# A change to a kernel

A Trainium2 kernel in raw Bass. Each change is traced through the code before it is run; then its result is given, and at the end why.

## The inputs

From the reference program:

~~~python
D_MODEL = 1024
BATCH = 1
SEQ = 256
DEPTH = 2
MEM_LEN = 256
N_EVEN = (DEPTH + 1) // 2
N_ODD = DEPTH // 2
EPS = 1e-6
NEG_BIG = -1e30
TINY = 1e-30
HGRN_HEADS = 4
HGRN_DK = 128
HGRN_DV = 128
HGRN_WIDTH = HGRN_HEADS * HGRN_DK
HGRN_CHUNK = 64
CONV_CH = D_MODEL - HGRN_WIDTH
CONV_WIDTH = 31
EVEN_IN = 4 * HGRN_WIDTH + 2 * CONV_CH
DA_HEADS = 8
DA_HEAD_DIM = 64
DA_VDIM = 2 * DA_HEAD_DIM
ODD_IN = 3 * DA_HEADS * 2 * DA_HEAD_DIM
Q_BLOCK = 128
REL_BUCKETS = 32
REL_MAX_DIST = 128
XA_HEADS = 4
XA_HEAD_DIM = D_MODEL // XA_HEADS
N_GROUPS = 4
EXPERTS_PER_GROUP = 4
N_EXPERTS = N_GROUPS * EXPERTS_PER_GROUP
TOP_K = 2
EXPERT_FF = 512
kernel_name = "hybrid_hgrn2_conv_diffattn_hmoe"
_drawn_inputs = setup_inputs
def setup_inputs(seed: int = 0) -> dict:
    key = jax.random.key(seed)
    ks = iter(jax.random.split(key, 40))
    nrm = lambda shape, scale: jax.random.normal(next(ks), shape, jnp.float32) * scale
    gain = lambda shape: 1.0 + nrm(shape, 0.05)
    D = D_MODEL
    return {
        "x": nrm((BATCH, SEQ, D), 1.0),
        "mem": nrm((BATCH, MEM_LEN, D), 1.0),
        "rel_bias": nrm((REL_BUCKETS, DA_HEADS), 0.5),
        "mem_norm_g": gain((D,)),
        "final_norm_g": gain((D,)),
        "hgrn_lb": nrm((N_EVEN, HGRN_WIDTH), 0.5),
        "norm_mix_g": gain((DEPTH, D)),
        "norm_xattn_g": gain((DEPTH, D)),
        "norm_ffn_g": gain((DEPTH, D)),
        "even_w_in": nrm((N_EVEN, D, EVEN_IN), D ** -0.5),
        "even_w_out": nrm((N_EVEN, HGRN_HEADS * HGRN_DV + CONV_CH, D), (HGRN_HEADS * HGRN_DV + CONV_CH) ** -0.5),
        "hgrn_norm_g": gain((N_EVEN, HGRN_DV)),
        "conv_dw": nrm((N_EVEN, CONV_WIDTH, CONV_CH), CONV_WIDTH ** -0.5),
        "conv_db": nrm((N_EVEN, CONV_CH), 0.02),
        "conv_ln_g": gain((N_EVEN, CONV_CH)),
        "conv_ln_b": nrm((N_EVEN, CONV_CH), 0.02),
        "odd_w_qkv": nrm((N_ODD, D, ODD_IN), D ** -0.5),
        "odd_w_out": nrm((N_ODD, DA_HEADS * DA_VDIM, D), (DA_HEADS * DA_VDIM) ** -0.5),
        "lam_q1": nrm((N_ODD, DA_HEAD_DIM), 0.1),
        "lam_k1": nrm((N_ODD, DA_HEAD_DIM), 0.1),
        "lam_q2": nrm((N_ODD, DA_HEAD_DIM), 0.1),
        "lam_k2": nrm((N_ODD, DA_HEAD_DIM), 0.1),
        "subln_g": gain((N_ODD, DA_VDIM)),
        "xa_wq": nrm((DEPTH, D, D), D ** -0.5),
        "xa_wkv": nrm((DEPTH, D, 2 * D), D ** -0.5),
        "xa_wo": nrm((DEPTH, D, D), D ** -0.5),
        "moe_w_grp": nrm((DEPTH, D, N_GROUPS), D ** -0.5),
        "moe_b_grp": nrm((DEPTH, N_GROUPS), 0.01),
        "moe_w_exp": nrm((DEPTH, D, N_EXPERTS), D ** -0.5),
        "moe_b_exp": nrm((DEPTH, N_EXPERTS), 0.01),
        "moe_w1": nrm((DEPTH, N_EXPERTS, D, EXPERT_FF), D ** -0.5),
        "moe_w3": nrm((DEPTH, N_EXPERTS, D, EXPERT_FF), D ** -0.5),
        "moe_w2": nrm((DEPTH, N_EXPERTS, EXPERT_FF, D), EXPERT_FF ** -0.5),
    }
def setup_inputs(seed=0):
    import zlib
    import numpy as np
    out = dict(_drawn_inputs(seed))
    spreads = {}
    factors = {'moe_b_grp': 3.312, 'moe_b_exp': 8.0}
    for name, (base, spread) in spreads.items():
        noise = np.random.default_rng([zlib.crc32(name.encode()), seed]).standard_normal(out[name].shape)
        drawn = base * np.exp(spread * noise) if base else spread * noise
        out[name] = __import__('jax').numpy.asarray(drawn.astype(out[name].dtype))
    for name, factor in factors.items():
        out[name] = (out[name] * factor).astype(out[name].dtype)
    return out
~~~

## The kernel

This version passes the check below. Parts that the changes do not touch are left out, as marked.

~~~python
import math
from contextlib import ExitStack
import numpy as np
import concourse.bass as bass
from concourse import mybir
F32 = mybir.dt.float32
I32 = mybir.dt.int32
R32 = mybir.dt.float32r
ALU = mybir.AluOpType
ACT = mybir.ActivationFunctionType
AX = mybir.AxisListType
P = 128
D, S, M = 1024, 256, 256
KD = D // P
TB = S // P
DEPTH = 2
EPS = 1e-6
# ... lines 18 to 28 left out
HH = 4
# ... lines 30 to 33 left out
RELS = 32
LEVELS = 7
# ... lines 36 to 46 left out
MIXC = (LEVELS + 1) * P + HH * CONVW
EARLY = 256 + DH + BW
def t5_onehot():
    rel = 2 * P - 1 - np.arange(BW)
    n = np.maximum(rel, 0)
    half = RELS // 2
    nf = np.maximum(n, 1).astype(np.float32)
    large = half + (np.log(nf / half) / np.float32(math.log(128 / half)) * half).astype(np.int32)
    bucket = np.where(n < half, n, np.clip(large, 0, RELS - 1))
# ... lines 56 to 60 left out
def shape_constants():
# ... lines 62 to 68 left out
    for lev in range(1, LEVELS + 1):
# ... lines 70 to 74 left out
class Own:
# ... lines 76 to 79 left out
    def inc(self, ins, sem):
        self.n[sem.name] = self.n.get(sem.name, 0) + 1
        ins.then_inc(sem, 1)
        self.last = (sem, self.value(sem))
    def wait(self, back=0):
        self.eng.wait_ge(self.last[0], self.last[1] - back)
# ... lines 86 to 93 left out
def build(nc, a, out):
    ctx = ExitStack()
    with ctx:
# ... lines 97 to 106 left out
        xs = sb("xs", [P, TB, D])
# ... lines 108 to 126 left out
        masks = mixc[:, 0:(LEVELS + 1) * P].rearrange("p (l t) -> p l t", t=P)
        dwT = mixc[:, (LEVELS + 1) * P:].rearrange("p (c j) -> p c j", j=CONVW)
# ... lines 129 to 132 left out
        bn, mv, crt, crs = st[:, 104:116], st[:, 116:120], st[:, 120:122], st[:, 122:124]
# ... lines 134 to 137 left out
        cve = st[:, 138:140]
# ... lines 139 to 155 left out
        qh = carve(3072, [1024])
# ... lines 157 to 159 left out
        upad = carve(7168, [HH, PAD + S])
        cacc = carve(8312, [HH, S])
# ... lines 162 to 166 left out
        scoresT = xs[:, 0, :].rearrange("p (a b) -> p a b", b=P)
        crossT = carve(0, [HH, P])
        oh = carve(9336, [TB, 512])
        ohsq = carve(11384, [TB, 512])
        cnorm = carve(10360, [TB, 512])
        csilu = carve(11384, [HH, S])
# ... lines 173 to 206 left out
        r16 = [carve(7036 + 32 * i, [TB, NE]) for i in range(8)]
        r1 = [carve(7292 + 2 * i, [TB, 1]) for i in range(10)]
        gate = carve(7312, [TB, NE])
        rank = carve(7344, [TB, NE + 2])
        nx = carve(7382, [NE])
        cumx = carve(7414, [NE + 1])
        zeros = carve(7432, [512])
        fgain = carve(7944, [D])
        spare = [nc.alloc_sbuf_tensor_at("spare", [P, UNIT], F32, offset=offsets["kmem"])[:, :],
                 carve(8968, [UNIT])]
        def bank(b):
            return ps[:, b, :]
        def pair(pj):
            b = 2 * (pj % 2)
            return ps[:, b:b + 2, :]
        landed = [sem(f"landed{i}") for i in range(SLOTS)]
        spare_in = [sem(f"spare{i}_in") for i in range(2)]
        names = """x_in mem_in small_in mixc_in early_in t5_stored t5_in
            fgain_in out_done piece_hi piece_lo piece_used hi_ready lo_ready b_ready kt_zero kt_ready proj_done proj_read_act proj_read_dve act_step dve_step upad_zero
            t5_row t5_read t5_turned t5_ready lb_zero lb_exp lam_dot lam_exp
            sq_act ms_ready rt_ready rs_ready xs_act xs_dve tr_done cs_ready hT_act hT_dve x_new
            f_ready ln_ready k_ready conv_done arg_ready exp_ready lev_ready
            lev_done lev_read cross_done cross_read o_done o_read o_sq oms_ready ort_ready on_ready
            ot_done ct_done cv_ready cr_ready cn_ready cb_done
            xsc_done xmax_ready xexp_ready xp_ready xpt_done xpt_read xo_done
            dsc_done dsc_read dmax_ready dexp_ready da_ready dat_done dat_read do_done do_read
            rl_done rexp_in rexp_ready member_ready rank_done table_ready
            psel_ready g_done hsel_used hsel_ready h_done sil_ready hid_ready t_done hturn_ready pturn_ready scatter_done y_done ysb_ready
            expert_done w13_free y_out
            xp xg xh xH xsil xhid xT xt xY xy xdone xstep""".split()
        q = {n: sem(n) for n in names}
        (x_in, mem_in, small_in, mixc_in, early_in, t5_stored, t5_in,
         fgain_in, out_done, piece_hi, piece_lo, piece_used, hi_ready, lo_ready, b_ready, kt_zero, kt_ready, proj_done, proj_read_act, proj_read_dve, act_step, dve_step, upad_zero,
         t5_row, t5_read, t5_turned, t5_ready, lb_zero, lb_exp, lam_dot, lam_exp,
         sq_act, ms_ready, rt_ready, rs_ready, xs_act, xs_dve, tr_done, cs_ready, hT_act, hT_dve, x_new,
         f_ready, ln_ready, k_ready, conv_done, arg_ready, exp_ready, lev_ready,
         lev_done, lev_read, cross_done, cross_read, o_done, o_read, o_sq, oms_ready, ort_ready, on_ready,
         ot_done, ct_done, cv_ready, cr_ready, cn_ready, cb_done,
         xsc_done, xmax_ready, xexp_ready, xp_ready, xpt_done, xpt_read, xo_done,
         dsc_done, dsc_read, dmax_ready, dexp_ready, da_ready, dat_done, dat_read, do_done, do_read,
         rl_done, rexp_in, rexp_ready, member_ready, rank_done, table_ready,
         psel_ready, g_done, hsel_used, hsel_ready, h_done, sil_ready, hid_ready, t_done, hturn_ready, pturn_ready, scatter_done, y_done, ysb_ready,
         expert_done, w13_free, y_out,
         xp, xg, xh, xH, xsil, xhid, xT, xt, xY, xy, xdone, xstep) = (q[n] for n in names)
        XSTEPS = 4
        def col_unit(w, c, by_row):
            v = w.rearrange("(p k) n -> p k n", k=KD) if by_row else w.rearrange("(k p) n -> p k n", p=P)
            return v[:, :, c * 512:(c + 1) * 512]
        def proj_source(L, u):
            if u < 6:
                if L == 0:
                    return col_unit(a["even_w_in"][0], (5, 4, 1, 0, 2, 3)[u], True)
                return col_unit(a["odd_w_qkv"][0], u, True)
            if u < 10:
                return col_unit(a["xa_wkv"][L], u - 6, True)
            if u < 12:
                return col_unit((a["even_w_out"] if L == 0 else a["odd_w_out"])[0], u - 10, False)
            if u < 14:
                return col_unit(a["xa_wq"][L], u - 12, True)
# ... lines 266 to 304 left out
            return split_at(L, u) * KD + k, hi[:, k % PIECES, :], lo[:, k % PIECES, :]
        def wait_piece_used(eng, L, u, k):
            n, k = split_at(L, u), k - PIECES
            if k < 0:
                n, k = n - 1, k + KD
            if n < 0:
                return
            if k == KD - 1:
                L_, i_ = divmod(n, len(SPLIT))
                eng.wait_ge(proj_done, L_ * PROJ + SPLIT[i_] + 1)
            else:
                eng.wait_ge(piece_used, n * (KD - 1) + k + 1)
        def turn_lo(L, t_):
            return hTlo[t_] if L == 0 and t_ in (T_MIX, T_OUT) else hTlo[2]
        def norm_turn(n):
            return {N_MIX0: (0, T_MIX), N_XA0: (0, T_XA), N_MIX1: (1, T_MIX), N_XA1: (1, T_XA)}.get(n)
        def plain_turns(n):
            return sum(norm_turn(m) is None for m in range(n + 1))
        def halves(b_, lev):
# ... lines 324 to 330 stand in the diff
            sp.dma_start(x[:, :, :], a["x"][0].rearrange("(b p) d -> p b d", p=P)).then_inc(x_in, 16)
            sp.wait_ge(small_in, 16)
            for L in range(DEPTH):
                for u in range(PROJ):
                    if u >= SLOTS:
                        sp.wait_ge(proj_done, L * PROJ + u - SLOTS + 1)
                    elif L > 0:
                        e = NE - 2 + u // EU
                        if u % EU == EU - 1:
                            sp.wait_ge(expert_done, (L - 1) * EX_DONE + e + 2)
                        else:
                            sp.wait_ge(w13_free, (L - 1) * NE + e + 1)
                    s_ = slot(L, u)
                    sp.dma_start(ring[:, s_, :].rearrange("p (k n) -> p k n", k=KD),
                                 proj_source(L, u)).then_inc(landed[s_], 16)
                    if (L, u) == (0, 0):
                        sp.dma_start(norm_buffers(N_MEM)[0], a["mem"][0].rearrange("(b p) d -> p b d", p=P)
                                     ).then_inc(mem_in, 16)
                        sp.dma_start(mixc[:, :], a["mixc"]).then_inc(mixc_in, 16)
                def load_expert(e, j, r):
                    s_ = slot(L, PROJ + EU * j + r)
                    if r < 2:
                        w = a["moe_w1" if r == 0 else "moe_w3"][L]
                        dst, done = (ring[:, s_, :], landed[s_]) if type(e) is not int or e != EXTRA else (spare[r], spare_in[r])
# ... lines 355 to 393 left out
        def _(pool):
# ... lines 395 to 411 left out
            def weigh_k(lev):
# ... lines 413 to 416 left out
                else:
                    pool.wait_ge(lev_done, lev - 1)
                g_.tensor_tensor(halves(Kt[lev % 2], lev)[0], halves(kh, lev)[0], halves(Ebuf[lev % 2], lev)[0],
                                 ALU.mult).then_inc(kt_ready, 1)
            for L in range(DEPTH):
                for u in SPLIT:
# ... lines 423 to 427 left out
                    if (L, u) == (0, 5):
                        for lev in range(1, LEVELS + 2):
# ... lines 430 to 432 left out
                        weigh_k(LEVELS + 1)
        @block.scalar
        def _(act):
# ... lines 436 to 439 left out
            def t5_rows():
                act.wait_ge(t5_row, 1)
                own.inc(s.activation(t5stage, bank(2)[0:DH, 0:BW], ACT.Copy), t5_read)
                own.wait()
                act.dma_start(bias_dram.ap(), t5stage).then_inc(t5_stored, 16)
            def constants():
                act.wait_ge(lb_zero, 1)
                own.inc(s.activation(lbe, lbz, ACT.Exp), lb_exp)
                act.wait_ge(lam_dot, 2)
                own.inc(s.activation(lamexp, lam2, ACT.Exp), lam_exp)
            def norm(n):
                src, dst, _ = norm_buffers(n)
                if n > N_MEM:
                    own.inc(s.activation(tbl, ones[:, 0:1], ACT.Sqrt), act_step)
# ... lines 454 to 456 left out
                own.inc(s.activation(rt, ms, ACT.Sqrt), rt_ready)
# ... lines 458 to 460 left out
            def split(L, u, half):
                for k in range(4 * half, 4 * half + 4):
                    n, hi, _ = piece(L, u, k)
                    if k == 0:
                        act.wait_ge(landed[slot(L, u)], arrival(L, u))
                    wait_piece_used(act, L, u, k)
                    own.inc(s.activation(hi, ring[:, slot(L, u), k * 512:(k + 1) * 512], ACT.Copy), piece_hi)
            def turn_hi(src, b, scale=1.0):
                own.inc(s.activation(hThi[:, 2 * b:2 * b + 2, :], src, ACT.Copy, scale=scale), hi_ready)
            def norm_T(n):
                if norm_turn(n) is not None:
# ... lines 472 to 480 left out
                    own.inc(s.activation(norm_buffers(n)[2][:, k, :], bank(4 + k // 2)[:, (k % 2) * S:(k % 2 + 1) * S],
                                         ACT.Copy, scale=gains[:, n, k:k + 1]), hT_act)
            def read_unit(L, u, dst, func=ACT.Copy):
                act.wait_ge(proj_done, L * PROJ + u + 1)
                own.inc(s.activation(dst, pair(L * PROJ + u), func), proj_read_act)
            def read_unit_T(L, u, dst, func=ACT.Copy):
                act.wait_ge(proj_done, L * PROJ + u + 1)
                own.inc(s.activation(dst, pair(L * PROJ + u).rearrange("p a (f t) -> p (a f) t", f=2), func),
                        proj_read_act)
            def flat(v):
                return v.rearrange("p (a b) -> p a b", a=2)
            def mixer0():
                def level_exp(lev):
                    act.wait_ge(arg_ready, 2 * lev)
                    own.inc(s.activation(Ebuf[lev % 2], Ebuf[lev % 2], ACT.Exp), exp_ready)
                split(0, 0, 1)
                split(0, 1, 0)
                read_unit(0, 0, flat(cacc[:, :, :].rearrange("p a b -> p (a b)")), ACT.Sigmoid)
                norm_T(N_MEM)
                split(0, 1, 1)
                act.wait_ge(tr_done, 4 * (N_MEM + 1))
                split(0, 2, 0)
                read_unit_T(0, 1, upad[:, :, PAD:])
                constants()
                split(0, 2, 1)
# ... lines 506 to 516 stand in the diff
                split(0, 5, 1)
                level_exp(1)
                level_exp(2)
                read_unit(0, 5, gh[:, :, :], ACT.Sigmoid)
                level_exp(3)
                read_unit_T(0, 6, kmem[:, 0:4, :])
                level_exp(4)
                level_exp(5)
                read_unit_T(0, 7, kmem[:, 4:8, :])
                level_exp(6)
                level_exp(7)
                read_unit(0, 8, vmem[:, :, 0:512])
                level_exp(8)
                act.wait_ge(o_done, 1)
                own.inc(s.activation(oh[:, :, :], ps[:, 4:6, :], ACT.Copy), o_read)
                own.wait()
                own.inc(s.activation(ohsq[:, :, :], oh[:, :, :], ACT.Square), o_sq)
# ... lines 534 to 545 stand in the diff
                    own.inc(s.activation(csilu[:, c, :], bank(4 + c // 2)[:, (c % 2) * S:(c % 2 + 1) * S], ACT.Silu,
                                         bias=vecs[:, R_LNB + c:R_LNB + c + 1],
                                         scale=vecs[:, R_LNG + c:R_LNG + c + 1]), cs_ready)
                for b in range(2):
                    act.wait_ge(cs_ready, 2 * b + 2)
                    turn_hi(csilu[:, 2 * b:2 * b + 2, :], 2 + b)
                out_units(0)
            def out_units(L):
                split(L, 10, 1)
                split(L, 11, 0)
                split(L, 11, 1)
                split(L, 12, 0)
            def read_memory(u):
                if u < 8:
                    read_unit_T(1, u, kmem[:, 4 * (u - 6):4 * (u - 5), :])
                else:
                    read_unit(1, u, vmem[:, :, 512 * (u - 8):512 * (u - 7)])
            def mixer1():
                act.wait_ge(t5_stored, 16)
                act.dma_start(biasrev, bass.AP(bias_dram, 0, [[1, P], [BW, DH], [1, 2 * P]])).then_inc(t5_in, 16)
                for u in range(4):
                    split(1, u, 1)
                    split(1, u + 1, 0)
# ... lines 569 to 574 left out
                split(1, 4, 1)
                split(1, 5, 0)
                read_unit(1, 4, vd[:, :, 0:512])
                split(1, 5, 1)
                read_unit(1, 5, vd[:, :, 512:1024])
# ... lines 580 to 600 left out
                split(1, 10, 0)
                act.wait_ge(do_read, DH)
                own.inc(s.activation(odsq, od[:, :, :], ACT.Square), o_sq)
                read_memory(9)
                act.wait_ge(oms_ready, 2)
                own.inc(s.activation(ort, oms, ACT.Sqrt), ort_ready)
# ... lines 607 to 610 left out
            def cross_attention(L):
                split(L, 12, 1)
                split(L, 13, 0)
                read_unit_T(L, 12, qx[:, 0:4, :])
                split(L, 13, 1)
# ... lines 616 to 627 left out
                split(L, 14, 0)
# ... lines 629 to 631 left out
                split(L, 14, 1)
                split(L, 15, 0)
                split(L, 15, 1)
            def moe(L):
# ... lines 636 to 644 left out
                with act.Fori(0, NE // 2) as it:
                    own.enter(it, per)
                    for j in range(2):
                        act.wait_ge(h_done, it * 2 + (L * NE + j + 1))
                        own.inc(s.activation(sil, bank(4)[:, 0:S], ACT.Silu), sil_ready)
# ... lines 650 to 653 left out
                        with act.If(x1 > x0):
                            with act.Fori(x0, x1) as X:
                                act.wait_ge(xH, X + 1)
                                s.activation(silx, bank(4)[:, 0:S], ACT.Silu).then_inc(xsil, 1)
# ... lines 658 to 660 left out
                if L + 1 < DEPTH:
                    split(L + 1, 0, 0)
            norm(N_MIX0)
            norm_T(N_MIX0)
            split(0, 0, 0)
# ... lines 666 to 683 left out
        def _(dve):
            v = nc.vector
            own = Own(dve)
            def step(ins, sem_=None):
                own.inc(ins, dve_step if sem_ is None else sem_)
                own.wait()
            def constants():
                lbv = vecs[:, R_LB:R_LB + 4]
                dve.wait_ge(small_in, 16)
                step(v.tensor_tensor(lbz, lbv, lbv, ALU.subtract), lb_zero)
                dve.wait_ge(early_in, 16)
                for i in range(2):
                    own.inc(v.tensor_tensor_reduce(lamrow[:, 2 * i, :], lamrow[:, 2 * i, :], lamrow[:, 2 * i + 1, :],
                                                   1.0, 0.0, ALU.mult, ALU.add, lam2[:, i:i + 1]), lam_dot)
                dve.wait_ge(lb_exp, 1)
                step(v.reciprocal(lbr, lbe))
                step(v.tensor_tensor(lbp, lbe, lbr, ALU.mult))
                step(v.tensor_tensor(lb, lbp, lbp, ALU.subtract))
                step(v.tensor_scalar(oml, lb, -1.0, 1.0, ALU.mult, ALU.add))
                step(v.tensor_scalar(sub, vecs[:, R_SUB:R_SUB + 1], 1.0 - LAM_INIT, None, ALU.mult))
                dve.wait_ge(lam_exp, 1)
                step(v.tensor_tensor(lamd, lamexp[:, 1:2], lamexp[:, 0:1], ALU.subtract))
                step(v.memset(lamv[:, 0:2], 1.0))
                for i in range(2):
                    step(v.tensor_scalar(lamv[:, 2 + i:3 + i], lamd, LAM_INIT, None, ALU.subtract))
            def norm(n):
                src, dst, _ = norm_buffers(n)
                wait_source(dve, n, 1)
                step(v.tensor_tensor_reduce(dst[:, 1, :], src[:, 1, :], src[:, 1, :], 1.0, 0.0, ALU.mult, ALU.add,
                                            ss[:, 1:2]))
                dve.wait_ge(sq_act, n + 1)
                own.inc(v.tensor_scalar(ms, ss, 1.0 / D, EPS, ALU.mult, ALU.add), ms_ready)
# ... lines 716 to 718 left out
            def turn_lo_part(L, t_, b, src, gain=None, waits=True):
                if waits:
                    dve.wait_ge(hi_ready, 4 * (4 * L + t_) + b + 1)
                for k in range(2):
                    lo, hi = turn_lo(L, t_)[:, 2 * b + k, :], hThi[:, 2 * b + k, :].bitcast(F32)
                    done = lo_ready if k else dve_step
                    if gain is None:
                        own.inc(v.tensor_tensor(lo, src[:, k * S:(k + 1) * S], hi, ALU.subtract), done)
                    else:
                        own.inc(v.scalar_tensor_tensor(out=lo, in0=src[:, k * S:(k + 1) * S], scalar=gain(k), in1=hi,
                                                       op0=ALU.mult, op1=ALU.subtract), done)
            def norm_T(n):
                if norm_turn(n) is not None:
                    for b in range(4):
                        turn_lo_part(*norm_turn(n), b, bank(4 + b), lambda k: gains[:, n, 2 * b + k:2 * b + k + 1])
                    return
                for k in range(4, 8):
                    if k % 2 == 0:
                        dve.wait_ge(tr_done, 4 * n + k // 2 + 1)
                    own.inc(v.tensor_scalar(norm_buffers(n)[2][:, k, :], bank(4 + k // 2)[:, (k % 2) * S:(k % 2 + 1) * S],
                                            gains[:, n, k:k + 1], None, ALU.mult), hT_dve)
                own.wait()
            def add_unit(L, u):
# ... lines 742 to 752 stand in the diff
                wait_read(dve, 0, 2)
                for h in range(HH):
                    own.inc(v.tensor_scalar(fgate[:, h * S:(h + 1) * S], fgate[:, h * S:(h + 1) * S],
                                            oml[:, h:h + 1], lb[:, h:h + 1], ALU.mult, ALU.add), dve_step)
                own.wait()
                step(v.tensor_scalar(lntmp, fgate, 1e-30, LN_SPLIT, ALU.max, ALU.mult))
                own.inc(v.tensor_scalar(logf, fgate, 1.0 / LN_SPLIT, None, ALU.max), dve_step)
                step(v.tensor_scalar(lntmp, lntmp, 1.0, None, ALU.min), f_ready)
                own.inc(v.tensor_scalar(kh, fgate, -1.0, 1.0, ALU.mult, ALU.add), k_ready)
                step(v.memset(scanmask, 1.0))
                step(v.memset(scanmask.rearrange("p (a b) -> p a b", b=P)[:, :, 0:1], 0.0))
                dve.wait_ge(ln_ready, 1)
                step(v.tensor_tensor(logf, logf, lntmp, ALU.add))
                step(v.tensor_tensor_scan(bcum, scanmask, logf, 0.0, ALU.mult, ALU.add), b_ready)
            def mixer0():
                def mul(lev):
                    dve.wait_ge(exp_ready, lev)
                    if lev == 1:
                        wait_read(dve, 0, 3)
                        dve.wait_ge(proj_done, 6)
                        for b_ in Qt:
                            own.inc(v.memset(b_, 0.0), dve_step)
                        own.wait()
                    step(v.tensor_tensor(halves(Qt[lev % 2], lev)[1], halves(qh, lev)[1], halves(Ebuf[lev % 2], lev)[1],
                                         ALU.mult), lev_ready)
                def take(lev):
                    b_ = 4 + 2 * (lev % 2)
                    src = ps[:, b_:b_ + 2, :].rearrange("p a (n t) -> p (a n) t", t=P)
                    mk = masks[:, lev:lev + 1, :].to_broadcast([P, 8, P])
                    dve.wait_ge(lev_done, lev + 1)
                    if lev == 0:
                        step(v.tensor_tensor(scoresT, src, mk, ALU.mult), lev_read)
                    else:
                        t_ = lntmp.rearrange("p (n t) -> p n t", t=P)
                        step(v.tensor_tensor(t_, src, mk, ALU.mult), lev_read)
                        step(v.tensor_tensor(scoresT, scoresT, t_, ALU.add))
                taps = iter(range(CONVW))
                def tap():
                    j = next(taps, None)
                    if j is None:
                        return
                    for c in range(HH):
                        w = dwT[:, c, j:j + 1]
                        if j == 0:
                            ins = v.tensor_scalar(cacc[:, c, :], upad[:, c, 0:S], w, vecs[:, R_DB + c:R_DB + c + 1],
                                                  ALU.mult, ALU.add)
                        else:
                            ins = v.scalar_tensor_tensor(out=cacc[:, c, :], in0=upad[:, c, j:j + S], scalar=w,
                                                         in1=cacc[:, c, :], op0=ALU.mult, op1=ALU.add)
                        own.inc(ins, conv_done if j == CONVW - 1 else dve_step)
                    own.wait()
                constants()
                dve.wait_ge(t5_stored, 16)
                for b_ in Kt:
                    own.inc(v.memset(b_, 0.0), kt_zero)
                wait_read(dve, 0, 1)
                step(v.tensor_tensor(upad[:, :, PAD:], upad[:, :, PAD:], cacc[:, :, :], ALU.mult))
                dve.wait_ge(upad_zero, 1)
                dve.wait_ge(mixc_in, 16)
                for _ in range(TAPS_BEFORE):
                    tap()
                forget()
                for _ in range(TAPS_AFTER):
                    tap()
                mul(1)
                for lev in range(3, LEVELS + 2):
                    take(lev - 3)
                    mul(lev - 1)
                    for _ in range(TAPS_PER_LEVEL):
# ... lines 822 to 844 stand in the diff
                    own.inc(v.tensor_scalar(cnorm[:, b_, :], bank(4 + b_), mv[:, 2 * b_:2 * b_ + 1], crs[:, b_:b_ + 1],
                                            ALU.subtract, ALU.mult), cn_ready)
                for b_ in range(2):
                    turn_lo_part(0, T_OUT, b_, bank(6 + b_), lambda k: vecs[:, R_HG:R_HG + 1])
                for b_ in range(2):
                    turn_lo_part(0, T_OUT, 2 + b_, csilu[:, 2 * b_:2 * b_ + 2, :].rearrange("p a b -> p (a b)"))
                add_unit(0, 10)
                add_unit(0, 11)
            def mixer1():
                def front(j):
                    hp, i = j // 2, j % 2
                    nk = P * (i + 1)
                    dve.wait_ge(dsc_done, j + 1)
                    sc = ps[:, 4:6, :].rearrange("p m (h k) -> p m h k", h=2)
                    for m in range(2):
                        step(v.tensor_tensor(sD[i][:, m, :, 0:nk], sc[:, m, :, 0:nk],
                                             biasd[:, 2 * hp:2 * hp + 2, 2 * P - nk:2 * P], ALU.add), dsc_read)
                    own.inc(v.tensor_reduce(dmx[:, 4 * i:4 * i + 4].rearrange("p (m h) -> p m h", m=2),
                                            sD[i][:, :, :, 0:nk], AX.X, ALU.max, negate=True), dmax_ready)
                def back(j):
# ... lines 865 to 870 left out
                    own.inc(v.tensor_tensor(sD[i][:, 1, :, 0:nk], sD[i][:, 1, :, 0:nk],
                                            rc[:, 2:4].unsqueeze(2).to_broadcast([P, 2, nk]), ALU.mult), dve_step)
                    own.wait()
                    for h in range(2):
                        own.inc(v.scalar_tensor_tensor(out=sD[i][:, 0, h, 0:nk], in0=sD[i][:, 0, h, 0:nk],
                                                       scalar=rc[:, h:h + 1], in1=sD[i][:, 1, h, 0:nk],
                                                       op0=ALU.mult, op1=ALU.add), da_ready)
# ... lines 878 to 885 left out
                own.wait()
                head_norm(od, odsq, DH, 2)
                for b_ in range(TB):
                    o_ = od[:, b_, :].rearrange("p (h c) -> p h c", c=P)
                    own.inc(v.tensor_tensor(o_, o_, ors[:, 8 * b_:8 * b_ + 8].unsqueeze(2).to_broadcast([P, 8, P]),
                                            ALU.mult), on_ready)
# ... lines 892 to 911 left out
            def moe(L):
                n = N_FFN0 if L == 0 else N_FFN1
                norm_T(n)
                own.inc(v.memset(zeros, 0.0), dve_step)
                for b_ in (*pturn, ysb[0]):
                    own.inc(v.memset(b_, 0.0), dve_step)
                own.inc(v.memset(ysb[1], 0.0), ysb_ready)
                own.inc(v.memset(rank[:, :, NE:], -1.0), dve_step)
# ... lines 920 to 923 left out
                def build_psel(e):
                    for b_ in range(TB):
                        for j in range(2):
                            last = b_ == TB - 1 and j == 1
                            own.inc(v.tensor_scalar(psel[:, b_, j * CAP:(j + 1) * CAP], iota[:, 0:CAP],
                                                    at(rank, b_, e + j), None, ALU.is_equal),
                                    psel_ready if last else dve_step)
# ... lines 931 to 936 left out
                step(v.tensor_tensor(lg, ps[:, 0:TB, 0:NG + NE],
                                     rbias[L].unsqueeze(1).to_broadcast([P, TB, NG + NE]), ALU.add))
# ... lines 939 to 944 left out
                step(v.tensor_tensor(r16[0].rearrange("p b (g e) -> p b g e", g=NG), e16.rearrange("p b (g e) -> p b g e", g=NG),
                                     r4[2].unsqueeze(3).to_broadcast([P, TB, NG, EPG]), ALU.add))
# ... lines 947 to 951 left out
                step(v.scalar_tensor_tensor(out=r16[4], in0=r16[3], scalar=-2 * BIG, in1=r16[0], op0=ALU.mult, op1=ALU.add))
# ... lines 953 to 958 left out
                step(v.tensor_tensor(r16[1], r16[3], r16[5], ALU.add), member_ready)
                dve.wait_ge(rexp_ready, 2 * L + 2)
                step(v.tensor_reduce(r1[2], r4[1], AX.X, ALU.add))
                step(v.reciprocal(r1[3], r1[2]))
                step(v.tensor_scalar(r1[9], r1[8], 1.0, None, ALU.add))
# ... lines 964 to 968 left out
                step(v.tensor_tensor(gate, r16[6], r16[7], ALU.add))
                dve.wait_ge(rank_done, L + 1)
                rk = rank[:, :, 0:NE]
                step(v.tensor_scalar(rk, bank(5)[:, 0:TB * NE].rearrange("p (b e) -> p b e", b=TB), 1.0, None, ALU.add))
# ... lines 973 to 977 left out
                step(v.tensor_tensor(cnt, r16[1][:, 0, :], r16[1][:, 1, :], ALU.add))
                step(v.tensor_scalar(nx, cnt, float(CAP), None, ALU.is_gt))
                for i in range(2, S // CAP):
                    step(v.tensor_scalar(cumx[:, 0:NE], cnt, float(CAP * i), None, ALU.is_gt))
                    step(v.tensor_tensor(nx, nx, cumx[:, 0:NE], ALU.add))
                step(v.tensor_copy(cumx[:, 0:1], xcarry))
                step(v.tensor_tensor_scan(cumx[:, 1:NE + 1], ones[:, 0:NE], nx, xcarry, ALU.mult, ALU.add))
                step(v.tensor_copy(xcarry, cumx[:, NE:NE + 1]))
                step(v.tensor_copy(xtab[:, :], cumx), table_ready)
                def build_pgate(e, o):
                    for b_ in range(TB):
                        for j in range(2):
                            at_ = (j ^ o) * CAP
                            own.inc(v.tensor_scalar(pgate[o][:, b_, at_:at_ + CAP], iota[:, 0:CAP], at(rank, b_, e + j),
                                                    at(gate, b_, e + j), ALU.is_equal, ALU.mult), dve_step)
                def take_gather(half, g, at_=6):
                    dve.wait_ge(g_done, g)
                    own.inc(v.tensor_tensor(hsel[:, 4 * half:4 * half + 4, :], bank(at_).rearrange("p (k t) -> p k t", t=P),
                                            gains[:, n, 4 * half:4 * half + 4].unsqueeze(2).to_broadcast([P, 4, P]),
# ... lines 997 to 1000 left out
                own.wait()
                per = {dve_step: 3 + 8, psel_ready: 1, hid_ready: 2, hturn_ready: 2, pturn_ready: 2, hsel_ready: 2}
# ... lines 1003 to 1026 left out
                for b_ in range(TB):
                    own.inc(v.tensor_tensor(x[:, b_, :].rearrange("p (c n) -> p c n", c=2),
                                            x[:, b_, :].rearrange("p (c n) -> p c n", c=2),
                                            ps[:, 2 * b_:2 * b_ + 2, :], ALU.add), x_new)
                own.wait()
            def further(e, n):
                x0, x1 = rounds(v, e)
                with dve.If(x1 > x0):
                    with dve.Fori(x0, x1) as X:
                        own.wait()
# ... lines 1037 to 1079 left out
        def _(pe):
# ... lines 1081 to 1106 left out
            def split_unit(L, u, t_, transposed, first=False):
# ... lines 1108 to 1111 left out
                h_lo = turn_lo(L, t_)
                for k in range(KD):
                    n, w_hi, w_lo = piece(L, u, k)
                    if first and k % 2 == 0:
                        pe.wait_ge(lo_ready, 4 * (4 * L + t_) + k // 2 + 1)
# ... lines 1117 to 1126 left out
            def unit(L, u, src, transposed, part=None):
# ... lines 1128 to 1133 left out
                if transposed:
                    for f in range(4) if part is None else (2 * part, 2 * part + 1):
# ... lines 1136 to 1138 left out
                else:
                    for b in range(TB) if part is None else (part,):
# ... lines 1141 to 1145 left out
            def mixer0():
                def level(lev):
                    if lev == 0:
                        kk, qq = kh, qh
                        pe.wait_ge(k_ready, 1)
                        wait_read(pe, 0, 3)
                    else:
                        kk, qq = Kt[lev % 2], Qt[lev % 2]
                        pe.wait_ge(lev_ready, lev)
                        pe.wait_ge(kt_ready, lev)
                    if lev == LEVELS + 1:
                        pe.wait_ge(lev_read, LEVELS)
                        for h in range(HH):
                            ins = t.matmul(bank(4)[:, h * P:(h + 1) * P], kk[:, h * S:h * S + P],
                                           qq[:, h * S + P:(h + 1) * S], start=True, stop=True)
                        ins.then_inc(cross_done, 1)
                        return
                    if lev >= 2:
                        pe.wait_ge(lev_read, lev - 1)
                    for i in range(8):
                        at = i * P
                        ins = t.matmul(bank(4 + 2 * (lev % 2) + i // 4)[:, (i % 4) * P:(i % 4 + 1) * P],
                                       kk[:, at:at + P], qq[:, at:at + P], start=True, stop=True)
                    ins.then_inc(lev_done, 1)
                keep_clock(12, 0)
                split_unit(0, 0, T_MIX, True, True)
                norm_T(N_MEM)
                pe.wait_ge(t5_read, 1)
                for u in range(1, 4):
                    split_unit(0, u, T_MIX, True)
                wait_hT(N_MEM)
                split_unit(0, 4, T_MIX, False)
                level(0)
# ... lines 1179 to 1186 stand in the diff
                for h in range(HH):
                    hv = slice(h * P, (h + 1) * P)
                    t.matmul(bank(4)[:, hv], scoresT[:, 2 * h, :], vh[:, 0, hv], start=True, stop=True)
                for h in range(HH):
                    hv = slice(h * P, (h + 1) * P)
                    t.matmul(bank(5)[:, hv], scoresT[:, 2 * h + 1, :], vh[:, 1, hv], start=True, stop=False)
                    ins = t.matmul(bank(5)[:, hv], crossT[:, h, :], vh[:, 0, hv], start=False, stop=True)
                ins.then_inc(o_done, 1)
                pe.wait_ge(conv_done, HH)
                pe.wait_ge(o_read, 1)
                for b in range(TB):
                    for c in range(HH):
                        ins = t.transpose(bank(4 + b)[:, c * P:(c + 1) * P], cacc[:, c, b * P:(b + 1) * P], ident)
                ins.then_inc(ct_done, 1)
                unit(0, 9, memT, False, part=1)
                pe.wait_ge(on_ready, 1)
                for h in range(HH):
                    for b in range(TB):
                        at = (h % 2) * S + b * P
                        ins = t.transpose(bank(6 + h // 2)[:, at:at + P], oh[:, b, h * P:(h + 1) * P], ident)
                ins.then_inc(ot_done, 1)
                pe.wait_ge(cn_ready, TB)
                for c in range(HH):
# ... lines 1210 to 1216 left out
            def mixer1():
# ... lines 1218 to 1266 left out
                pe.wait_ge(on_ready, 1 + TB)
# ... lines 1268 to 1306 left out
            def moe(L):
# ... lines 1308 to 1325 left out
                def gather(half, ks=range(4), to=6):
                    for k in (4 * half + k_ for k_ in ks):
# ... lines 1328 to 1333 left out
                def first(it, j, tokens, done, start_sem=None, half_used=None, half_ready=None):
                    for r in range(2):
                        if type(it) is int and it == EXTRA // 2 and j == 0:
# ... lines 1337 to 1342 left out
                        for k in range(KD):
                            if r == 0 and k == KD // 2 and half_ready is not None:
                                pe.wait_ge(hsel_ready, half_ready)
                            for c in range(2):
                                ins = t.matmul(bank(4)[64 * c:64 * c + 64, r * S:(r + 1) * S], tokens[:, k, :],
                                               w[:, k, c, :], start=(k == 0), stop=(k == KD - 1))
                                if start_sem is not None:
                                    ins.then_inc(start_sem, 1)
                                    start_sem = None
                            if r == 1 and k == KD // 2 - 1 and half_used is not None:
# ... lines 1353 to 1361 left out
                def second(it, j, hidden, dst, swap, done):
                    pe.wait_ge(landed[slot(L, PROJ + EU * j + 2)], where(it, j, 2))
                    w = ring[:, slot(L, PROJ + EU * j + 2), :].rearrange("p (c m n) -> p c m n", c=2, m=2)
                    for c in range(2):
                        for m in range(2):
                            at = m * P + c * CAP
                            for o in range(2):
                                half = slice(64 * (o ^ swap), 64 * (o ^ swap) + 64)
                                ins = t.matmul(dst[half, :], hidden[:, at:at + CAP],
# ... lines 1371 to 1381 left out
                def where(it, j, r):
                    u, skipped = PROJ + EU * j + r, 0
                    if j == 0 and r < 2 and (type(it) is not int or it > 0):
# ... lines 1385 to 1395 left out
                def experts(it):
                    for j in range(2):
# ... lines 1398 to 1423 left out
                        with pe.If(x1 > x0):
                            with pe.Fori(x0, x1) as X:
# ... lines 1426 to 1439 left out
                                for b in range(TB):
                                    for o in range(2):
                                        half = slice(64 * o, 64 * o + 64)
                                        ins = t.matmul(bank(2 * b + o), tsbx[half, b * P:(b + 1) * P], ysbx[half, :],
# ... lines 1444 to 1465 left out
def lay_out(inputs):
# ... lines 1467 to 1481 left out
    arrays["in_mixc"] = np.concatenate(
        [masks, g["conv_dw"][0].reshape(CONVW, HH, P).transpose(2, 1, 0).reshape(P, -1)], 1)
# ... lines 1484 to 1501 left out
~~~

## The check

Each version is built for the chip and then run in the instruction-level simulator with its race detector on. The run must end, and the outputs must be finite and agree with the reference within bounds. A version can fail by a data race, a semaphore race, a deadlock, NaN or inf, wrong values, a read of memory that it has not written, or a refusal by the build. The simulator fills memory that was never written with NaN and refuses most reads of bytes that still belong to an earlier tile.

## Change 1, to the kernel above

~~~diff
--- before.py
+++ after.py
@@ -324,7 +324,7 @@
             m = 2 ** (lev - 1)
             w = b_.rearrange("p (n s m) -> p n s m", s=2, m=m)
             return w[:, :, 0, :], w[:, :, 1, :], m
-        TAPS_BEFORE, TAPS_AFTER, TAPS_PER_LEVEL = 6, 11, 3
+        TAPS_BEFORE, TAPS_AFTER, TAPS_PER_LEVEL = 3, 14, 3
         block = ctx.enter_context(nc.Block())
         @block.sync
         def _(sp):
@@ -506,11 +506,11 @@
                 split(0, 3, 0)
                 read_unit(0, 2, flat(fgate), ACT.Sigmoid)
                 split(0, 3, 1)
-                split(0, 4, 0)
-                read_unit(0, 3, flat(qh), ACT.Silu)
                 act.wait_ge(f_ready, 1)
                 own.inc(s.activation(lntmp, lntmp, ACT.Ln), act_step)
                 own.inc(s.activation(logf, logf, ACT.Ln), ln_ready)
+                split(0, 4, 0)
+                read_unit(0, 3, flat(qh), ACT.Silu)
                 split(0, 4, 1)
                 split(0, 5, 0)
                 read_unit(0, 4, vh[:, :, :])
@@ -534,12 +534,12 @@
                 split(0, 10, 0)
                 act.wait_ge(oms_ready, 1)
                 own.inc(s.activation(ort[:, 0:8], oms[:, 0:8], ACT.Sqrt), ort_ready)
+                act.wait_ge(cv_ready, 1)
+                own.inc(s.activation(crt, cve, ACT.Sqrt), cr_ready)
                 read_unit(0, 9, vmem[:, :, 512:1024])
                 act.wait_ge(ot_done, 1)
                 for b in range(2):
                     turn_hi(bank(6 + b).rearrange("p (f t) -> p f t", f=2), b, vecs[:, R_HG:R_HG + 1])
-                act.wait_ge(cv_ready, 1)
-                own.inc(s.activation(crt, cve, ACT.Sqrt), cr_ready)
                 for c in range(HH):
                     if c % 2 == 0:
                         act.wait_ge(cb_done, c // 2 + 1)
@@ -742,11 +742,13 @@
                 h = (u % 2) * 512
                 dve.wait_ge(proj_done, L * PROJ + u + 1)
                 step(v.tensor_tensor(x[:, :, h:h + 512], x[:, :, h:h + 512], pair(L * PROJ + u), ALU.add), proj_read_dve)
-            def head_norm(o, osq, nh, blocks):
+            def head_norm(o, osq, nh, blocks, meanwhile=None):
                 n = nh * TB
                 dve.wait_ge(o_sq, blocks)
                 step(v.tensor_reduce(oss[:, 0:n], osq.rearrange("p b (h c) -> p (b h) c", c=P), AX.X, ALU.add))
                 own.inc(v.tensor_scalar(oms[:, 0:n], oss[:, 0:n], 1.0 / P, EPS, ALU.mult, ALU.add), oms_ready)
+                if meanwhile is not None:
+                    meanwhile()
                 dve.wait_ge(ort_ready, blocks)
                 step(v.reciprocal(ors[:, 0:n], ort[:, 0:n]))
             def forget():
@@ -822,23 +824,24 @@
                         tap()
                 take(LEVELS - 1)
                 mul(LEVELS + 1)
-                take(LEVELS)
                 dve.wait_ge(cross_done, 1)
                 step(v.tensor_copy(crossT[:, :, :], bank(4).rearrange("p (n t) -> p n t", t=P)), cross_read)
+                take(LEVELS)
                 for _ in range(CONVW):
                     tap()
-                head_norm(ohsq, ohsq, HH, 1)
+                def channel_stats():
+                    dve.wait_ge(ct_done, 1)
+                    for b_ in range(TB):
+                        own.inc(v.bn_stats(bn[:, 6 * b_:6 * b_ + 6], bank(4 + b_)), dve_step)
+                    own.wait()
+                    for b_ in range(TB):
+                        own.inc(v.bn_aggr(mv[:, 2 * b_:2 * b_ + 2], bn[:, 6 * b_:6 * b_ + 6]), dve_step)
+                    own.wait()
+                    own.inc(v.tensor_scalar(cve, mv.rearrange("p (b t) -> p b t", t=2)[:, :, 1], EPS, None, ALU.add), cv_ready)
+                head_norm(ohsq, ohsq, HH, 1, channel_stats)
                 o_ = oh[:, :, :].rearrange("p b (h c) -> p (b h) c", c=P)
                 step(v.tensor_tensor(o_, o_, ors[:, 0:8].unsqueeze(2).to_broadcast([P, 8, P]), ALU.mult))
                 step(v.tensor_tensor(oh[:, :, :], oh[:, :, :], gh[:, :, :], ALU.mult), on_ready)
-                dve.wait_ge(ct_done, 1)
-                for b_ in range(TB):
-                    own.inc(v.bn_stats(bn[:, 6 * b_:6 * b_ + 6], bank(4 + b_)), dve_step)
-                own.wait()
-                for b_ in range(TB):
-                    own.inc(v.bn_aggr(mv[:, 2 * b_:2 * b_ + 2], bn[:, 6 * b_:6 * b_ + 6]), dve_step)
-                own.wait()
-                own.inc(v.tensor_scalar(cve, mv.rearrange("p (b t) -> p b t", t=2)[:, :, 1], EPS, None, ALU.add), cv_ready)
                 dve.wait_ge(cr_ready, 1)
                 step(v.reciprocal(crs, crt))
                 for b_ in range(TB):
@@ -1179,8 +1182,10 @@
                 split_unit(0, 5, T_MIX, False)
                 for half in range(7):
                     unit(0, 6 + half // 2, memT, half < 4, part=half % 2)
-                    level(half + 1)
-                level(8)
+                    if half < 6:
+                        level(half + 1)
+                level(LEVELS + 1)
+                level(LEVELS)
                 wait_read(pe, 0, 4)
                 pe.wait_ge(lev_read, LEVELS + 1)
                 pe.wait_ge(cross_read, 1)
~~~

### Trace

1. Hunks in order.
 - Tap constants go from 6/11/3 to 3/14/3 (`cacc`, `upad`).
 - ACT: `split(0, 4, 0)` and `read_unit(0, 3, ...)` move below the two Ln activations (`lntmp`, `logf`, `qh`, `f_ready`, `ln_ready`, `piece_hi`, `proj_read_act`).
 - ACT: the `crt` square root and its `cv_ready` wait move above `read_unit(0, 9, ...)` and `turn_hi`.
 - DVE: `head_norm` gains a `meanwhile` callback.
 - DVE: the `crossT` copy moves above `take(LEVELS)`; the channel statistics become `channel_stats`, run inside `head_norm` (`bn`, `mv`, `cve`, banks 4 and 5).
 - PE: levels run 1 to 6 in the loop, then level 8, then level 7 (banks 4, 6, 7; `Kt`, `Qt`; `lev_done`, `cross_done`).

2. Taps. Before the level loop the old count is 6+11=17 and the new one 3+14=17. The loop over lev 3 to 8 offers 6×3=18, giving 35, more than 31, and `for _ in range(CONVW)` catches any rest. `next(taps, None)` ends the iterator, so j still runs 0 to 30 once each and `conv_done` rises by 4 at j=30. `forget()` now starts after three taps, still behind `wait_read(dve, 0, 2)`. PE issues `norm_T(N_MEM)` before unit 2, so its place after the memory turn on PE is unchanged.

3. ACT's first move. Could `act.wait_ge(f_ready, 1)` wait for something now behind it? `f_ready` is incremented in `forget`, which needs the read of unit 2, and `read_unit(0, 2, flat(fgate), ...)` stands before the wait. Earlier DVE waits in `mixer0` are `small_in`, `early_in`, `lb_exp`, `lam_exp`, `t5_stored`, the read of unit 1, `upad_zero` and `mixc_in`. None needs unit 3 or the first half of unit 4. PE may stall on unit 4's pieces, but DVE does not wait for unit 4 here. After `f_ready`, DVE reaches `ln_ready`, which ACT posts from the two Ln instructions without a further wait. No cycle.

4. The order of splits among themselves is unchanged (3 second half, 4 first half, 4 second half), and so is the order of unit reads (2, 3, 4), so `piece_hi` and `proj_read_act` keep their meanings. `qh` arrives later; PE level 0 has `wait_read(pe, 0, 3)` and `mul(1)` has `wait_read(dve, 0, 3)`. Both readers are covered.

5. PE's new order. Trips: half=0 issues unit 6 part 0 and level 1; half=3 issues unit 7 part 1 and level 4; half=5 issues unit 8 part 1 and level 6; half=6 issues only unit 9 part 0. Then level 8, then level 7. `lev_done` gets 1 from level 0, 7 from level 6, and 8 from level 7, since level 8 returns after `cross_done`. `take(7)` waits for 8, which still means level 7.

6. Can level 8 start before its inputs exist? It waits for `lev_ready` 8, `kt_ready` 8 and `lev_read` 7. On DVE the last loop trip, lev=8, runs `take(5)` and `mul(7)`; then `take(6)` gives `lev_read` 7 and `mul(8)` gives `lev_ready` 8. `take(6)` needs `lev_done` 7, level 6, already issued. On the pool, `weigh_k(8)` waits `lev_done, lev - 1`, that is 7. Neither needs level 7. ACT's `level_exp(8)` follows `read_unit(0, 8, ...)`, needing unit 8, done by half 5. The producer of `arg_ready` is in omitted lines; the printed waits give no cycle.

7. Do levels 8 and 7 overwrite operands? Level 8 uses `Kt[0]`, `Qt[0]`, last read by level 6; both writers are behind `lev_done` 7. Level 7 uses `Kt[1]`, `Qt[1]`, for which no level 9 exists. `lev_ready` 8 implies 7, and `kt_ready` likewise, so level 7's own waits are already met.

8. PSUM. Level 8 writes bank 4, last holding level 6; `lev_read` 7 says that was read. Level 7 writes banks 6 and 7, last holding level 5, read at `lev_read` 6. While PE writes 6 and 7, DVE copies bank 4 into `crossT`: different banks, which the Trainium skill's PSUM page says do not collide. The output matmuls into 4 and 5 follow `lev_read` 8 and `cross_read` 1.

9. Deadlock on DVE? It waits for `cross_done` before `take(7)`. PE posts `cross_done` from level 8 before level 7, and level 8 needs nothing after DVE's `mul(8)`. Had only DVE been reordered, PE's old order would also have run; both suit.

10. `crossT = carve(0, [HH, P])` covers carve words 0 to 511. It is now written before `take(7)`, which writes `t_ = lntmp...`, and possibly while PE reads `Kt[1]` and `Qt[1]`. Does word 0 belong to `lntmp`, `Kt[1]` or `Qt[1]`? Those definitions are among the omitted lines. The printed carves show `qh` at 3072, `upad` at 7168, `cacc` at 8312, none overlapping. `scoresT` is in `xs`. If words 0 to 511 belong to a buffer dead after the gate work or after weight 8, the move is safe; an overlap with `lntmp` would destroy `crossT` before PE reads it. The printed lines establish no overlap, so this stays the open risk.

11. ACT's second move. ACT now waits `cv_ready` after `ort_ready`. DVE: `oms_ready`, then `channel_stats` waits `ct_done`, posts `cv_ready`, and only then waits `ort_ready`. PE posts `ct_done` after `conv_done` and `o_read`, both earlier, and before `unit(0, 9, memT, False, part=1)`. So ACT does not wait on unit 9 or `on_ready` through this path. ACT's read of unit 9 then follows, and PE's later `on_ready` wait comes from DVE after `ort_ready`. The chain runs forward.

12. Banks 4 and 5 for the statistics: ACT's copy into `oh` ended at `o_read`, PE transposed `cacc` there, and `ct_done` orders `bn_stats`. Meanwhile PE writes bank 3 of pair(9). The next PE write to 4 after that is behind `cn_ready` or `on_ready`, both later than the statistics. The two `own.wait()` calls order `bn` into `mv` into `cve`, and ACT reads `cve` behind `cv_ready`.

13. Small buffers. `channel_stats` writes `st` columns 104 to 119 and `cve` 138 to 139 while `oms` is being read by ACT and `ort` written. `crt` is 120 to 121. The columns of `oss`, `oms`, `ort`, `ors` are omitted; no printed slice collides. `ors` is computed from `ort` after `ort_ready`, and `crs` after `cr_ready`, still waited for. The second `head_norm(od, odsq, DH, 2)` passes no callback and is unchanged. `channel_stats` is defined before its call, and every operand was legal on DVE in the same form.

14. Weighing: the reordered levels, the semaphore counts and the banks agree on both engines, and no wait cycle appears. The riskiest new access is the early `crossT` write; its source is closed by `dve.wait_ge(cross_done, 1)` and its reader by `pe.wait_ge(cross_read, 1)`, while its aliasing with `lntmp` or level 7's operands rests on omitted lines. The forecast is a pass; should it fail, wrong values or a race through that buffer come first.

Verdict before the run: it passes the check (chance of passing: 73 in 100).

### Result

The version failed with a data race.

~~~text
RaceCondition: Single-core race (core 0)
READ(xs) without proper synchronization with prior op WRITE(xs) which is DVE instruction #201, but this READ is only synchronized with DVE instructions through #200.
Prior Instruction I-2018 : DVE TensorTensor wait:S[lev_read]>=8 out=[dt.float32@xs_set:[[2048, 128], [1, 1024]]] in=[dt.float32@xs_set:[[2048, 128], [1, 1024]], dt.float32@xs_set+1024:[[2048, 128], [1, 1024]]] op=AluOpType.add  update:S[dve_step]++1
Current Instruction I-3919 :  PE Matmult wait:S[cross_read]>=1 out=[dt.float32@ps_set+2048:[[4096, 128], [1, 128]]] in=[dt.float32@arena_set+5120:[[13432, 128], [1, 128]], dt.float32@xs_set:[[2048, 128], [1, 128]]] start_tensor_calc=True stop_tensor_calc=True tile_size=(128, 128) tile_position=(0, 0) 
~~~

## Trying a fix

The message sets PE's output matmul, which reads `scoresT` in `xs` after `cross_read` 1, against DVE #201, an add in `xs` that increments `dve_step`. That add is the last one in `take(LEVELS)`. `lev_read` 8 comes from the mask multiply before it, so it says that banks 6 and 7 were read, not that the add is complete. In the version before the change, the `crossT` copy followed the add behind its `own.wait()`, so `cross_read` 1 covered both. The change moved the copy above `take(LEVELS)`, and the add lost its signal; steps 8 and 13 counted only the banks and `crossT`. PE needs a signal that covers the final add. Making that add the second `cross_read` and waiting for 2 keeps the early copy. Earlier adds precede it on DVE, each waited for; no other printed reader of `scoresT` has the slip.

~~~diff
--- before.py
+++ after.py
@@ -788,5 +788,5 @@
                         t_ = lntmp.rearrange("p (n t) -> p n t", t=P)
                         step(v.tensor_tensor(t_, src, mk, ALU.mult), lev_read)
-                        step(v.tensor_tensor(scoresT, scoresT, t_, ALU.add))
+                        step(v.tensor_tensor(scoresT, scoresT, t_, ALU.add), cross_read if lev == LEVELS else None)
                 taps = iter(range(CONVW))
                 def tap():
@@ -1189,5 +1189,5 @@
                 wait_read(pe, 0, 4)
                 pe.wait_ge(lev_read, LEVELS + 1)
-                pe.wait_ge(cross_read, 1)
+                pe.wait_ge(cross_read, 2)
                 for h in range(HH):
                     hv = slice(h * P, (h + 1) * P)
~~~

The copy posts 1 and DVE waits for it before `take(LEVELS)`; the final add posts 2. PE's wait for 2 therefore covers `crossT` and every write of `scoresT`, and DVE needs nothing from PE past level 7. One `dve_step` fewer is counted by `Own`. The remaining risk is the left-out placement of `lntmp`: if it overlaps `crossT`, wrong values would now show. A pass is likelier. Chance of passing: 84 in 100.

The patched version passed the check.

The pass confirms that the race is gone and that no other fault the check can see follows, wrong values included; the patched version was not run on a chip. The patch cures the fault and gives up no part of the change. Moving the `crossT` copy back behind `take(LEVELS)` would give up the early copy. Correction: "steps 8 and 13" should read steps 8 and 14; step 13 treats the small buffers.

## Why change 1 failed

The rule comes from the message and the code: a reader on another engine must be ordered after the writes of its operand, here by a wait on an increment that covers the last of them. Before the change, DVE's program order and `own.wait()` gave one semaphore that cover. A chip could be harmed as well: the Trainium skill's architecture page says that engines synchronize only through semaphores and calls unsynced access a real hazard, so PE may read stale scores (not run).

The trace in hindsight. Step 8 stopped short, in a sentence that is true of the banks: "The output matmuls into 4 and 5 follow `lev_read` 8 and `cross_read` 1." It tested the banks being overwritten and did not ask whether those two values cover the SBUF operands. Setting the moved copy beside `take`, `step` and PE's waits shows the lost cover before any run.

Step 14 repeated the gap, closing `crossT`'s reader by `cross_read` without noting that the same wait had also guarded `scoresT`. Its ranked risk, `crossT` aliasing, is not what the message reports, and the patched version passed with the early copy in place.

To carry over. When an instruction is moved ahead of another on its engine, check whether its increment was what ordered a reader after that other one. List each reader's operands and find what orders the reader after the writes of each.
